# A change to a kernel

A Trainium2 kernel in raw Bass. Each change is traced through the code before it is run; then its result is given, and at the end why.

## The inputs

From the reference program:

~~~python
D_MODEL = 1024
BATCH = 1
SEQ = 512
DEPTH = 2
GRID_W = 64
CTX_LEN = 256
HEAD_DIM = 64
N_Q_HEADS = 8
N_KV_HEADS = 2
GQA_GROUP = N_Q_HEADS // N_KV_HEADS
ROPE_THETA = 10000.0
Q_BLOCK = 128
DN_HEADS = 4
DN_HEAD_DIM = 64
CONV_K = 5
HG_HEADS = 4
HG_HEAD_DIM = 64
CHUNK = 64
N_EXPERTS = 16
D_EXPERT = 1408
CAPACITY_FACTOR = 2
MOD_INIT = 0.5
ATTN_Q_W = N_Q_HEADS * HEAD_DIM
ATTN_KV_W = N_KV_HEADS * HEAD_DIM
DN_W = DN_HEADS * DN_HEAD_DIM
HG_W = HG_HEADS * HG_HEAD_DIM
IN_COLS = ATTN_Q_W + 2 * ATTN_KV_W + 4 * DN_W + 4 * DN_HEADS + 5 * HG_W
kernel_name = 'hybrid_prefix_dit_trunk'
_drawn_inputs = setup_inputs
def setup_inputs(seed: int = 0) -> dict:
    key = jax.random.key(seed)
    ks = jax.random.split(key, 20)
    f32 = jnp.float32
    def nrm(k, shape, scale):
        return jax.random.normal(k, shape, f32) * scale
    dt = jnp.exp(jax.random.uniform(ks[12], (DEPTH, 2, DN_HEADS), f32, math.log(1e-3), math.log(1e-1)))
    return {
        'x': nrm(ks[0], (BATCH, SEQ, D_MODEL), 1.0),
        'c': nrm(ks[1], (BATCH, D_MODEL), 1.0),
        'ctx': nrm(ks[2], (BATCH, CTX_LEN, D_MODEL), 1.0),
        'c_ctx': nrm(ks[3], (D_MODEL,), 1.0),
        'w_mod': nrm(ks[4], (DEPTH, D_MODEL, 6 * D_MODEL), MOD_INIT * D_MODEL ** -0.5),
        'b_mod': nrm(ks[5], (DEPTH, 6 * D_MODEL), 0.01),
        'w_in': nrm(ks[6], (DEPTH, D_MODEL, IN_COLS), D_MODEL ** -0.5),
        'w_out': nrm(ks[7], (DEPTH, D_MODEL, D_MODEL), D_MODEL ** -0.5),
        'attn_q_norm': 1.0 + nrm(ks[8], (DEPTH, HEAD_DIM), 0.1),
        'attn_k_norm': 1.0 + nrm(ks[9], (DEPTH, HEAD_DIM), 0.1),
        'dn_conv': nrm(ks[10], (DEPTH, CONV_K, 3 * DN_W), CONV_K ** -0.5),
        'dn_a_log': jnp.log(jax.random.uniform(ks[11], (DEPTH, 2, DN_HEADS), f32, 1.0, 16.0)),
        'dn_dt_bias': dt + jnp.log(-jnp.expm1(-dt)),
        'dn_norm': 1.0 + nrm(ks[13], (DEPTH, DN_HEAD_DIM), 0.1),
        'hg_lower_bounds': nrm(ks[14], (DEPTH, 2, HG_W), 0.1),
        'hg_norm': 1.0 + nrm(ks[15], (DEPTH, HG_HEAD_DIM), 0.1),
        'moe_router': nrm(ks[16], (DEPTH, D_MODEL, N_EXPERTS), D_MODEL ** -0.5),
        'moe_w_gate': nrm(ks[17], (DEPTH, N_EXPERTS, D_MODEL, D_EXPERT), D_MODEL ** -0.5),
        'moe_w_up': nrm(ks[18], (DEPTH, N_EXPERTS, D_MODEL, D_EXPERT), D_MODEL ** -0.5),
        'moe_w_down': nrm(ks[19], (DEPTH, N_EXPERTS, D_EXPERT, D_MODEL), D_EXPERT ** -0.5),
    }
def setup_inputs(seed=0):
    import zlib
    import numpy as np
    out = dict(_drawn_inputs(seed))
    spreads = {}
    factors = {'ctx': 2.798,
     'b_mod': 4.637,
     'attn_q_norm': 8.0,
     'attn_k_norm': 8.0,
     'dn_norm': 3.743,
     'hg_lower_bounds': 8.0,
     'hg_norm': 3.715}
    for name, (base, spread) in spreads.items():
        noise = np.random.default_rng([zlib.crc32(name.encode()), seed]).standard_normal(out[name].shape)
        drawn = base * np.exp(spread * noise) if base else spread * noise
        out[name] = jnp.asarray(drawn.astype(out[name].dtype))
    for name, factor in factors.items():
        out[name] = (out[name] * factor).astype(out[name].dtype)
    return out
~~~

## The kernel

This version passes the check below. Parts that the changes do not touch are left out, as marked.

~~~python
from contextlib import ExitStack
import concourse.bass as bass
from concourse import mybir
import numpy as np
F32 = mybir.dt.float32
F32R = mybir.dt.float32r
I32 = mybir.dt.int32
ACT = mybir.ActivationFunctionType
ALU = mybir.AluOpType
AX = mybir.AxisListType.X
P = 128
DEPTH, D = 2, 1024
CTX, LAT = 256, 512
TOK = CTX + LAT
NT, NT_CTX, NT_LAT = TOK // P, CTX // P, LAT // P
KT = D // P
# ... lines 17 to 25 left out
NE, FF = 16, 1408
FT = FF // P
CAP_L, CAP_C = 2 * LAT // NE, 2 * CTX // NE
CAP = CAP_L + CAP_C
EPS = 1e-6
GRID_W = 64
ROPE_THETA = 10000.0
GROUPS = [(0, 512, "T"), (512, 256, "T"), (768, 384, "C"), (1152, 384, "C"),
# ... lines 34 to 41 left out
def out_tiles(layer):
    return range(NT_CTX if layer == DEPTH - 1 else 0, NT)
# ... lines 44 to 55 left out
def constants():
# ... lines 57 to 92 left out
    row, col = (t // GRID_W).astype(np.float32), (t % GRID_W).astype(np.float32)
# ... lines 94 to 101 left out
        self.sem, self.per_layer = sem, per_layer
    def n(self, layer, count):
        return layer * self.per_layer + count
def trunk_program(nc, t):
    ctx = ExitStack()
    with ctx:
        def sb(name, shape, dt=F32):
            return ctx.enter_context(nc.sbuf_tensor(name, shape, dt))
        def sem(name, per_layer=0):
            return Signal(ctx.enter_context(nc.semaphore(name)), per_layer)
# ... lines 112 to 118 left out
        lbT = sb("lbT", [P, DEPTH, 4])
        omlT = sb("omlT", [P, DEPTH, 4])
# ... lines 121 to 146 left out
        def share(name, at, *dims, dt=F32R):
            n = int(np.prod(dims))
            assert at + n <= ARENA
            v = nc.alloc_sbuf_tensor_at(name, [P, n], dt, offset=arena_at + 4 * at)[:, :]
            if len(dims) == 1:
                return v
            names = "abcde"[:len(dims)]
            return v.rearrange(f"p ({' '.join(names)}) -> p {' '.join(names)}", **dict(zip(names, dims)))
        ps = ctx.enter_context(nc.psum_tensor("ps", [P, 8, 512], F32))
        def view(at, *dims):
            n = int(np.prod(dims))
            assert at + n <= ARENA
            v = arena[:, at:at + n]
            if len(dims) == 1:
                return v
            names = "abcde"[:len(dims)]
            return v.rearrange(f"p ({' '.join(names)}) -> p {' '.join(names)}", **dict(zip(names, dims)))
# ... lines 164 to 175 left out
        dz = view(23600, NT, 272)
        hgc = view(25232, 6, TOK)
        hgt = view(29840, NT, 512)
        ycat = view(32912, NT, D)
# ... lines 180 to 222 left out
        gu = [share(f"gu{i}", 2 * FF * i, 2, FF, dt=F32) for i in range(4)]
        down = view(11264, FT, D)
        hT2 = view(11264, KT, TOK)
# ... lines 226 to 237 stand in the diff
        Gm = view(40096, NT, CAP)
        w_slot = view(40672, 1)
# ... lines 240 to 306 left out
        vnw = sem("vnw", 12)
        avm = sem("avm", 12)
# ... lines 309 to 315 stand in the diff
        zmul = sem("zmul", 24)
        hgram = sem("hgram", 28)
# ... lines 318 to 325 left out
        hstate = sem("hstate", 2)
        hout = sem("hout", 12)
# ... lines 328 to 335 stand in the diff
        wov = sem("wov", 12)
        logit = sem("logit", 1)
# ... lines 338 to 351 left out
        wta = sem("wta", 16)
        guld = [sem(f"guld{i}", 64 * 16) for i in range(4)]
# ... lines 354 to 359 stand in the diff
        dfree = sem("dfree", 48)
        h_a = sem("h_a", 48)
        h_v = sem("h_v", 48)
# ... lines 363 to 401 left out
        def sync_program(sp):
            for layer in range(DEPTH):
                for g, (src, n) in enumerate(loads(layer)):
                    k = layer * LOADS + g
# ... lines 406 to 413 stand in the diff
                            sp.dma_start(modrow[r:r + 1, :], t["b_mod"][layer:layer + 1, :]).then_inc(bmod.sem, 16)
                    sp.dma_start(wst[k % WRING][:, :, 0:n], src.rearrange("(f p) n -> p f n", p=P)) \
                        .then_inc(wload[k % WRING].sem, 16)
                sp_experts(sp, layer)
            sp.wait_ge(scv.sem, scv.n(DEPTH - 1, 1 + NE * 2 * len(out_tiles(DEPTH - 1))))
            sp.dma_start(t["out"][0].rearrange("(i p) d -> p i d", p=P), x[:, NT_CTX:NT, :]).then_inc(s_out.sem, 16)
            sp.wait_ge(s_out.sem, 16)
        def scalar_program(act):
# ... lines 422 to 437 left out
            for dst, src in ins:
                act.dma_start(dst, src).then_inc(s_in.sem, 16)
            act.wait_ge(s_rowsT.sem, 1)
            nc.scalar.activation(rowsT[:, :], ps[:, 7, 0:84], ACT.Copy).then_inc(s_cond.sem, 1)
            nc.scalar.activation(condT[:, :], ps[:, 7, 68:84], ACT.Silu).then_inc(s_cond.sem, 1)
# ... lines 443 to 453 left out
        def act_norm(act, layer, which):
            act.wait_ge(s_in.sem, 16 * N_IN)
            if which == 1:
                act.wait_ge(wov.sem, wov.n(layer, 2 * len(out_tiles(layer))))
# ... lines 458 to 476 left out
        def act_proj(act, layer):
            for u, (g, kind, a, seg, n) in enumerate(proj_units()):
# ... lines 479 to 483 left out
                src = ps[:, u % 6, 0:n]
                c0 = GROUPS[g][0]
# ... lines 486 to 516 left out
        def pe_mod(pe, layer):
# ... lines 518 to 532 left out
            for m, part in enumerate((0, 1, 3, 4)):
                for f in range(KT):
                    c0 = part * D + f * P
# ... lines 536 to 538 left out
        def pe_norm(pe, layer, which):
            for f in range(KT):
                if f == 0:
                    pe.wait_ge(normed.sem, normed.n(layer, 6 * which + 6))
                if f >= 3:
                    evacuated = (hT_a, hT_v)[(f - 3) % 2]
                    pe.wait_ge(evacuated.sem, evacuated.n(layer, 4 * which + (f - 3) // 2 + 1))
                b = 2 * (f % 3)
                for i in range(NT):
                    bank, c0 = (b, i * P) if i < NT_CTX else (b + 1, (i - NT_CTX) * P)
                    src = (xn if which == 0 else xn2)[:, i, f * P:(f + 1) * P]
                    ins = nc.tensor.transpose(ps[:, bank, c0:c0 + P], src, ident)
                ins.then_inc(normT.sem, 1)
        def pe_proj(pe, layer):
# ... lines 553 to 556 left out
            for u, (g, kind, a, seg, n) in enumerate(units):
# ... lines 558 to 561 left out
                for f in range(KT):
                    out = ps[:, u % 6, 0:n]
                    if kind == "T":
                        lhs, rhs = hT[:, f, a * P:(a + 1) * P], w[:, f, 0:n]
                    else:
                        c0 = (0, CTX)[seg]
                        lhs, rhs = w[:, f, a * P:(a + 1) * P], hT[:, f, c0:c0 + n]
# ... lines 569 to 602 left out
        def dve_mod(dve, layer):
            dve.wait_ge(bmod.sem, bmod.n(layer, 32))
            for g in range(N_MOD):
                dve.wait_ge(modmm.sem, modmm.n(layer, g + 1))
                row = modrow[0:2, g * 512:(g + 1) * 512]
                part = g // 2
# ... lines 609 to 614 left out
            for m in range(4):
                src = ps[:, 6, 16 * m:16 * m + 16].rearrange("p (f v) -> p f v", v=2)
# ... lines 617 to 640 left out
        def dve_attention(dve, layer):
# ... lines 642 to 653 left out
            for i in range(NT):
                src = qk[:, i, 0:512].rearrange("p (k j d) -> p k j d", k=2, d=HD)
# ... lines 656 to 658 left out
                src = qk[:, i, 512:640].rearrange("p (k d) -> p k d", d=HD)
# ... lines 660 to 665 left out
            for i in range(NT_LAT):
# ... lines 667 to 670 left out
                for half in range(2):
                    src = q.rearrange("p (a b h d) -> p a b h d", b=2, h=2, d=16)[:, :, :, 1 - half, :]
# ... lines 673 to 702 left out
            def conv_step(n):
# ... lines 704 to 707 left out
                else:
                    dve.wait_ge(conv.sem, conv.n(layer, n - 5))
                    ins = nc.vector.scalar_tensor_tensor(convout[:, j, :], convin[:, j, k:k + 772], w,
                                                         convout[:, j, :], ALU.mult, ALU.add)
                ins.then_inc(conv.sem, 1)
            row_max(0)
# ... lines 714 to 719 stand in the diff
                if u >= 1:
                    finish(u - 1)
            finish(attn_units(layer) - 1)
        def act_attention(act, layer):
            for p in range(5):
# ... lines 725 to 727 left out
                nc.scalar.activation(qkT[:, p, 512:768], ps[:, b + 1, 0:256], ACT.Copy).then_inc(qktev.sem, 1)
# ... lines 729 to 738 left out
            for u in range(attn_units(layer)):
# ... lines 740 to 746 left out
                nc.scalar.activation(probT[u % 2][:, 0:na * P], ps[:, 4, 0:na * P], ACT.Copy).then_inc(pt_a.sem, 1)
        def pe_attention(pe, layer):
# ... lines 749 to 759 left out
            def scores(u):
# ... lines 761 to 764 left out
                part = slice(kv * HD, (kv + 1) * HD)
# ... lines 766 to 807 left out
        def dve_deltanet(dve, layer):
# ... lines 809 to 832 left out
            for d in range(2):
# ... lines 834 to 846 left out
                for i in range(NT):
                    link(nc.vector.tensor_tensor(Dm[:, i], Dm[:, i], mask_bc(causal), ALU.mult))
                    dve.wait_ge(gram.sem, gram.n(layer, base + i + 1))
                    for hb in range(2):
                        bank = 2 * (i % 3) + hb
                        src = ps[:, bank, 0:256].rearrange("p (b k t) -> p b k t", b=2, k=2)
# ... lines 853 to 860 left out
                for level in range(LEVELS):
# ... lines 862 to 872 left out
                    for i in range(NT):
# ... lines 874 to 881 left out
                        else:
                            dve.wait_ge(trm.sem, trm.n(layer, 30 * d + 6 * (level - 1) + i + 1))
                            if level < LEVELS - 1:
                                v = TR[:, i].rearrange("p a h t -> p (a h t)")
                                src = ps[:, i, :]
                            else:
                                v = TR[:, i, 1].rearrange("p h t -> p (h t)")
                                src = ps[:, i, 256:512]
# ... lines 890 to 907 left out
                for n in range(NCH - 1):
                    dve.wait_ge(step.sem, step.n(layer, 11 * d + n + 1))
                    nc.vector.tensor_tensor(S[:, seq[n + 1], :, :],
                                            ps[:, 4 + n % 2, 0:128].rearrange("p (b v) -> p b v", b=2),
                                            Uc[:, seq[n], :, :], ALU.add).then_inc(stepv.sem, 1)
                outs = list(out_tiles(layer))
                base_o = len(outs) * d
                def fresh_values(i):
                    dve.wait_ge(zmm.sem, zmm.n(layer, base_o + outs.index(i) + 1))
                    for hb in range(2):
                        bank = 2 * (i % 2) + hb
                        src = ps[:, bank, 0:256].rearrange("p (k b t) -> p k b t", k=2, b=2)
# ... lines 920 to 929 left out
                def outputs(i):
# ... lines 931 to 933 left out
                    src = ps[:, 4 + i % 2, 0:256]
                    if d == 0:
                        nc.vector.tensor_tensor(yd, ot, src, ALU.add).then_inc(outv.sem, 1)
                    else:
                        link(nc.vector.tensor_tensor(ot, ot, src, ALU.add))
                        nc.vector.tensor_tensor(yd, yd, ot, ALU.add).then_inc(outv.sem, 1)
                for i in outs:
                    fresh_values(i)
                    if i > outs[0]:
# ... lines 943 to 955 stand in the diff
                oh = ycat[:, i, c0:c0 + 256].rearrange("p (h d) -> p h d", d=HD)
                nc.vector.tensor_tensor(oh, oh, head_bc(rs[:, 4 * i:4 * i + 4]), ALU.mult)
                zh = z[:, i, :].rearrange("p (h d) -> p h d", d=HD)
                ins = nc.vector.tensor_tensor(zh, zh, mask_bc(w), ALU.mult)
            link(ins)
            link(nc.vector.tensor_tensor(o, o, z, ALU.mult))
        def act_gated(act, layer, which):
            act.wait_ge(go_ss.sem, go_ss.n(layer, which + 1))
            link_act(nc.scalar.activation(rs[:, 0:24], ss2[:, 0:24], ACT.Ln))
            nc.scalar.activation(rs[:, 0:24], rs[:, 0:24], ACT.Exp, scale=-0.5).then_inc(go_rs.sem, 1)
        def act_deltanet(act, layer):
            for j in range(6):
                act.wait_ge(conv.sem, conv.n(layer, 24 + j + 1))
                nc.scalar.activation(convout[:, j, :], convout[:, j, :], ACT.Silu).then_inc(convact.sem, 1)
            nc.scalar.activation(bt[:, :, :], dz[:, :, 256:264], ACT.Exp, scale=-1.0).then_inc(gate_a.sem, 1)
# ... lines 971 to 975 left out
            for i in range(NT):
# ... lines 977 to 979 left out
                nc.scalar.activation(dt[:, i, 512:768], ps[:, b + 1, 0:256], ACT.Copy).then_inc(dtev.sem, 1)
# ... lines 981 to 991 left out
            for d in range(2):
                base = 6 * d
                if d == 1:
                    act.wait_ge(outv.sem, outv.n(layer, len(out_tiles(layer))))
# ... lines 996 to 1000 left out
                nc.scalar.activation(vke[:, :, :, 0:HD], dt[:, :, 512:768].rearrange("p i (h d) -> p i h d", d=HD),
                                     ACT.Copy).then_inc(vke_v.sem, 1)
                for level in range(1, LEVELS):
                    for i in range(NT):
# ... lines 1005 to 1009 left out
                        nc.scalar.activation(Um[:, i], ps[:, 6 + i % 2, 0:256].rearrange("p (h t) -> p h t", h=4),
                                             ACT.Copy).then_inc(uev.sem, 1)
# ... lines 1012 to 1015 left out
                for i in range(NT):
                    act.wait_ge(gmm.sem, gmm.n(layer, base + i + 1))
                    act.wait_ge(gev_v.sem, gev_v.n(layer, base + i + 1))
                    for par in range(2):
                        bank = 2 * (i % 2) + par
                        nc.scalar.activation(ykT[:, i, :, par, :], ps[:, bank, 0:128].rearrange("p (b t) -> p b t", b=2),
                                             ACT.Copy)
# ... lines 1023 to 1029 stand in the diff
            for i in range(NT):
                if i >= 3:
                    pe.wait_ge(dtev.sem, dtev.n(layer, i - 2))
                c0 = i * P if i < NT_CTX else i * P + 4
# ... lines 1034 to 1046 left out
            for d in range(2):
                base = 6 * d
                if d == 1:
                    pe.wait_ge(outv.sem, outv.n(layer, len(out_tiles(layer))))
# ... lines 1051 to 1169 left out
        def dve_hgrn(dve, layer):
            V = hgt[:, :, 0:256]
            for d in range(2):
                f = hgc[:, 2 + 2 * d:4 + 2 * d, :]
                if d == 0:
                    link(nc.vector.memset(reset, 1.0))
# ... lines 1176 to 1187 stand in the diff
                    ins = nc.vector.tensor_tensor_scan(Cc[:, j].rearrange("p c t -> p (c t)"),
                                                       reset.rearrange("p c t -> p (c t)"),
                                                       gpad[:, j].rearrange("p c t -> p (c t)"), 0.0, ALU.mult, ALU.add)
# ... lines 1191 to 1234 left out
                for n in range(14):
# ... lines 1236 to 1239 left out
                    if n == 2:
                        dve.wait_ge(er_a.sem, er_a.n(layer, d + 1))
                        qd, kd = (ED, ER) if d == 0 else (ER, ED)
                        nc.vector.tensor_tensor(qd, qd, hgc[:, 0:2, :], ALU.mult)
                        nc.vector.tensor_tensor(kd, kd, kk, ALU.mult).then_inc(qe_v.sem, 1)
# ... lines 1245 to 1250 stand in the diff
                for n in range(NCH - 1):
                    for pair in range(2):
# ... lines 1253 to 1259 left out
                for n, i in enumerate(outs):
                    dve.wait_ge(hout.sem, hout.n(layer, len(outs) * d + n + 1))
                    y = ycat[:, i, 768:1024]
                    for hb in range(2):
                        dst = y.rearrange("p (b h t) -> p b h t", b=2, h=2)[:, :, hb, :]
                        src = ps[:, 2 * (i % 2) + hb, 0:128].rearrange("p (b t) -> p b t", b=2)
                        if d == 0:
                            ins = nc.vector.tensor_copy(dst, src)
                        else:
                            ins = nc.vector.tensor_tensor(dst, dst, src, ALU.add)
# ... lines 1270 to 1275 stand in the diff
            for d in range(2):
                f = hgc[:, 2 + 2 * d:4 + 2 * d, :]
                if d == 1:
# ... lines 1279 to 1285 stand in the diff
                ins.then_inc(g_a.sem, 1)
                off = 1 - d
# ... lines 1288 to 1299 left out
                for i in range(NT):
                    act.wait_ge(kett.sem, kett.n(layer, 6 * d + i + 1))
                    nc.scalar.activation(ket[:, i, :], ps[:, 6 + i % 2, 0:256], ACT.Copy).then_inc(ketev.sem, 1)
                for i in range(NT):
                    act.wait_ge(umh.sem, umh.n(layer, 6 * d + i + 1))
                    for par in range(2):
                        ins = nc.scalar.activation(Uh[:, 2 * i + par, :, :],
# ... lines 1307 to 1313 stand in the diff
                for n in range(14):
                    level, j = divmod(n, 2)
# ... lines 1316 to 1352 left out
                for n, i in enumerate(outs):
                    if n >= 2:
                        pe.wait_ge(houtv.sem, houtv.n(layer, len(outs) * d + n - 1))
# ... lines 1356 to 1364 left out
                                                   start=True, stop=True)
                    ins.then_inc(hout.sem, 1)
# ... lines 1367 to 1377 stand in the diff
                ins.then_inc(yt.sem, 1)
            for n in range(4):
                v, half = divmod(n, 2)
                if n >= 2:
# ... lines 1382 to 1389 stand in the diff
                    u = len(outs) * g + n
                    if u >= 6:
                        pe.wait_ge(wov.sem, wov.n(layer, u - 5))
                    for f in range(KT):
                        ins = nc.tensor.matmul(ps[:, u % 6, :], lhsT=yT[:, f, i * P:(i + 1) * P], rhs=w[:, f, :],
                                               start=(f == 0), stop=(f == KT - 1))
                    ins.then_inc(wo.sem, 1)
# ... lines 1397 to 1403 stand in the diff
                nc.scalar.activation(yT[:, f, c0:512], ps[:, b, c0:512], ACT.Copy)
                nc.scalar.activation(yT[:, f, 512:768], ps[:, b + 1, 0:256], ACT.Copy).then_inc(yt_a.sem, 1)
            for n in range(4):
                v, half = divmod(n, 2)
                act.wait_ge(gbmm.sem, gbmm.n(layer, n + 1))
# ... lines 1409 to 1415 stand in the diff
                nc.vector.tensor_copy(yT[:, f, c0:512], ps[:, b, c0:512])
                nc.vector.tensor_copy(yT[:, f, 512:768], ps[:, b + 1, 0:256]).then_inc(yt_v.sem, 1)
            dve.wait_ge(gbev.sem, gbev.n(layer, 4))
            outs = list(out_tiles(layer))
            for u in range(2 * len(outs)):
# ... lines 1421 to 1427 left out
                nc.vector.tensor_tensor(xs, xs, otmp2[u % 2], ALU.add).then_inc(wov.sem, 1)
        def sp_experts(sp, layer):
            wg, wu, wd = t["moe_w_gate"], t["moe_w_up"], t["moe_w_down"]
# ... lines 1431 to 1439 stand in the diff
                r0, r1 = 4 * n, min(4 * n + 4, FT)
                src = wd[layer, bass.ds(e, 1), r0 * P:r1 * P, :].rearrange("e (r p) n -> p (e r) n", p=P)
                sp.dma_start(down[:, r0:r1, :], src).then_inc(dld[n].sem, 16)
            sp.wait_ge(wov.sem, wov.n(layer, 2 * len(out_tiles(layer))))
            for k in range(8):
                gate_up(0, k)
            sp.wait_ge(logit.sem, logit.n(layer, 1))
# ... lines 1447 to 1455 left out
        def expert_shape(layer):
            tiles = list(out_tiles(layer))
            seqs = [((NT_CTX, NT), CAP_L, 0), ((0, NT_CTX), CAP_C, CAP_L)][:1 if layer == DEPTH - 1 else 2]
# ... lines 1459 to 1464 stand in the diff
            for i in range(NT):
                for f in range(KT):
# ... lines 1467 to 1474 left out
            for i in range(NT):
                bank, c0 = (7, i * P) if i < NT_CTX else (5, (i - NT_CTX) * P)
# ... lines 1477 to 1479 left out
            def spread(e):
                pe.wait_ge(affm_v.sem, e + (affm_v.n(layer, 1)))
                nc.tensor.matmul(ps[:, 6, :], lhsT=ones16[:, :], rhs=affm[0:NE, CTX:TOK], start=True, stop=True)
                nc.tensor.matmul(ps[:, 7, 0:CTX], lhsT=ones16[:, :], rhs=affm[0:NE, 0:CTX], start=True, stop=True) \
                    .then_inc(bc_mm.sem, 1)
            def gather(e):
                pe.wait_ge(picked.sem, e + picked.n(layer, 1))
                for f in range(KT):
                    bank, c0 = 6 + f // 4, (f % 4) * P
# ... lines 1489 to 1502 left out
            def lo_ready(e, item):
                if item in POOL_ITEMS:
                    n = len(POOL_ITEMS)
                    pe.wait_ge(lo_p.sem, e * n + (layer * 16 * n + POOL_ITEMS.index(item) + 1))
                else:
                    n = 2 * KT - len(POOL_ITEMS)
                    pe.wait_ge(lo_v.sem, e * n + (layer * 16 * n + item + 1 - sum(p < item for p in POOL_ITEMS)))
            pe.sem_inc(scm.sem, 1)
            spread(0)
            gather(0)
# ... lines 1513 to 1537 stand in the diff
                    for ft in range(4 * b, min(4 * b + 4, FT)):
                        ins = nc.tensor.transpose(ps[:, b, (ft % 4) * CAP:(ft % 4 + 1) * CAP],
                                                  sg[0:CAP, ft * P:(ft + 1) * P], ident[0:CAP, 0:CAP])
                    ins.then_inc(htm.sem, 1)
                for n in range(3):
# ... lines 1543 to 1549 left out
                    ins.then_inc(dfree.sem, 1)
# ... lines 1551 to 1553 left out
                for u in range(2 * len(tiles)):
# ... lines 1555 to 1562 left out
                    for part, y in enumerate((ye_hi, ye_lo)):
                        ins = nc.tensor.matmul(ps[:, banks[u], :], lhsT=WT[0:rows_e, tiles[i], :],
                                               rhs=y[0:rows_e, half * 512:half * 512 + 512], start=(part == 0),
                                               stop=(part == 1))
                    ins.then_inc(scm.sem, 1)
# ... lines 1568 to 1573 stand in the diff
                for half in range(2):
                    act.wait_ge(gath.sem, e * 2 + gath.n(layer, half + 1))
# ... lines 1576 to 1582 left out
                for half in range(2):
                    act.wait_ge(xe_w.sem, e * 2 + xe_w.n(layer, half + 1))
                    fs = slice(4 * half, 4 * half + 4)
                    nc.scalar.activation(xsplit[:, fs, 0, 0:rows_e], xe[:, fs, 0:rows_e], ACT.Copy).then_inc(xe_a.sem, 1)
            def turned(e):
# ... lines 1588 to 1590 left out
                nc.scalar.activation(WT[0:rows_e, i0:4, :].rearrange("p i t -> p (i t)"),
                                     ps[0:rows_e, 3, i0 * P:4 * P], ACT.Copy)
                nc.scalar.activation(WT[0:rows_e, 4:6, :].rearrange("p i t -> p (i t)"), ps[0:rows_e, 4, 0:256], ACT.Copy)
# ... lines 1594 to 1613 stand in the diff
                    nc.scalar.activation(hTm[:, 4 * b:4 * b + nt, 0:rows_e],
                                         ps[:, b, 0:nt * CAP].rearrange("p (f c) -> p f c", c=CAP)[:, :, 0:rows_e],
                                         ACT.Copy).then_inc(hta.sem, 1)
# ... lines 1617 to 1621 left out
            with act.Fori(0, NE - 1) as e:
                expert(e, False)
# ... lines 1624 to 1629 stand in the diff
            link(nc.vector.memset(Gm, 0.0))
            dve.sem_inc(scv.sem, 1)
# ... lines 1632 to 1634 left out
            nc.vector.tensor_tensor(aff[:, :, 0:NE], lg, lmax[:, :].unsqueeze(2).broadcast_to([P, NT, NE]),
                                    ALU.subtract).then_inc(aff_v.sem, 1)
# ... lines 1637 to 1662 left out
            def choose(e):
                dve.wait_ge(bc_mm.sem, e + bc_mm.n(layer, 1))
                for i in tiles:
                    bank, hi, me = (7, NT_CTX, i) if i < NT_CTX else (6, NT_LAT, i - NT_CTX)
# ... lines 1667 to 1683 left out
            def gathered(e):
                dve.wait_ge(xe_a.sem, e * 2 + xe_a.n(layer, 2))
                nc.vector.tensor_tensor(xsplit[:, :, 1, 0:rows_e], xe[:, :, 0:rows_e],
                                        xsplit[:, :, 0, 0:rows_e].bitcast(F32), ALU.subtract).then_inc(xe_v.sem, 1)
            own_affinity(0)
            choose(0)
# ... lines 1690 to 1707 stand in the diff
                for half, cols in enumerate(halves_e):
                    nc.vector.scalar_tensor_tensor(ye[0:rows_e, cols], ps[0:rows_e, 3 + half, :], w_slot[0:rows_e, :],
                                                   gateM[0:rows_e, cols], ALU.mult, ALU.mult).then_inc(ye_v.sem, 1)
                for half, cols in enumerate(halves_e):
                    dve.wait_ge(ye_v.sem, e * 6 + (layer * 96 + half + 1))
                    nc.vector.tensor_copy(ye_hi[0:rows_e, cols], ye[0:rows_e, cols]).then_inc(ye_v.sem, 1)
                for half, cols in enumerate(halves_e):
                    dve.wait_ge(ye_v.sem, e * 6 + (layer * 96 + half + 3))
                    nc.vector.tensor_tensor(ye_lo[0:rows_e, cols], ye[0:rows_e, cols], ye_hi[0:rows_e, cols].bitcast(F32),
                                            ALU.subtract).then_inc(ye_v.sem, 1)
                for u in range(2 * len(tiles)):
# ... lines 1719 to 1723 left out
                    nc.vector.tensor_tensor(xs, xs, ps[:, banks[u], :], ALU.add).then_inc(scv.sem, 1)
        def pool_program(pool):
# ... lines 1726 to 1734 stand in the diff
        block.scalar(scalar_program)
        block.tensor(tensor_program)
# ... lines 1737 to 1754 left out
~~~

## The check

Each version is built for the chip and then run in the instruction-level simulator with its race detector on. The run must end, and the outputs must be finite and agree with the reference within bounds. A version can fail by a data race, a semaphore race, a deadlock, NaN or inf, wrong values, a read of memory that it has not written, or a refusal by the build. The simulator fills memory that was never written with NaN and refuses most reads of bytes that still belong to an earlier tile.

## Change 1, to the kernel above

~~~diff
--- before.py
+++ after.py
@@ -226,12 +226,13 @@
         xn2 = view(22528, NT, D)
         gu_lo = [share(f"gu_lo{i}", 2 * FF * i, 2, FF) for i in range(4)]
         gu_hi = [share(f"gu_hi{i}", 31616 + FF * i, FF) for i in range(4)]
-        xsplit = share("xsplit", 28672, KT, 2, CAP)
+        xsplits = [share("xsplit0", 28672, KT, 2, CAP), share("xsplit1", 28672, KT, 2, CAP_L)]
+        up_sum = view(37248, FF)
         sg = view(30208, FF)
         xe = view(30208, KT, CAP)
         hTm = view(37248, FT, CAP)
         ye = view(38304, D)
-        rjunk = view(38304, 512)
+        rjunk = view(38816, 512)
         ye_lo = share("ye_lo", 38304, D)
         ye_hi = share("ye_hi", 37248, D)
         WT = share("WT", 39328, NT, P)
@@ -309,7 +310,7 @@
         outv = sem("outv", 12)
         go_ss = sem("go_ss", 2)
         go_rs = sem("go_rs", 2)
-        f_v = sem("f_v", 2)
+        f_v = sem("f_v", 4)
         g_a = sem("g_a", 2)
         zsub = sem("zsub", 24)
         zexp = sem("zexp", 24)
@@ -328,8 +329,8 @@
         houtv = sem("houtv", 12)
         mixed = sem("mixed", 1)
         yt = sem("yt", 8)
-        yt_a = sem("yt_a", 4)
-        yt_v = sem("yt_v", 4)
+        yt_a = sem("yt_a", 6)
+        yt_v = sem("yt_v", 2)
         gbmm = sem("gbmm", 4)
         gbev = sem("gbev", 4)
         wo = sem("wo", 12)
@@ -354,6 +355,10 @@
         dld = [sem(f"dld{i}", 16 * 16) for i in range(3)]
         gufree = sem("gufree", 256)
         hi_a = sem("hi_a", 256)
+        gate_lo = sem("gate_lo")
+        gate_sum = sem("gate_sum")
+        up_lo = sem("up_lo")
+        up_sums = sem("up_sums")
         lo_v = sem("lo_v", 16 * (2 * KT - len(POOL_ITEMS)))
         lo_p = sem("lo_p", 16 * len(POOL_ITEMS))
         xe_w = sem("xe_w", 34)
@@ -406,8 +411,12 @@
                     if k >= WRING:
                         sp.wait_ge(wfree.sem, k - WRING + 1)
                     if g == N_MOD + len(GROUPS):
-                        sp.wait_ge(mixed.sem, mixed.n(layer, 1))
-                    if g == 0:
+                        sp.wait_ge(houtv.sem, houtv.n(layer, 2 * len(out_tiles(layer))))
+                    if layer and g < 2:
+                        sp.wait_ge(gufree.sem, gufree.n(layer - 1, 256))
+                        if g == 1:
+                            sp.wait_ge(dfree.sem, dfree.n(layer - 1, 48))
+                    if g == 2:
                         if layer:
                             sp.wait_ge(scv.sem, scv.n(layer - 1, 193))
                         for r in range(2):
@@ -714,6 +723,10 @@
             for u in range(attn_units(layer)):
                 if u < 30:
                     conv_step(u)
+                if u < 4:
+                    f = hgc[:, 2 + u, :]
+                    nc.vector.tensor_scalar(f, f, omlT[:, layer, u:u + 1], lbT[:, layer, u:u + 1], ALU.mult, ALU.add) \
+                        .then_inc(f_v.sem, 1)
                 if u + 1 < attn_units(layer):
                     row_max(u + 1)
                 evacuate(u)
@@ -943,13 +956,14 @@
                         outputs(i - 1)
                 outputs(NT - 1)
                 dve.wait_ge(outv.sem, outv.n(layer, base_o + len(outs)))
-            dve_gated(dve, layer, 0, 512, dz[:, :, 0:256])
-        def dve_gated(dve, layer, which, c0, z):
+        def dve_squares(dve, layer, which, c0):
             o = ycat[:, :, c0:c0 + 256]
             link(nc.vector.tensor_tensor(sqg, o, o, ALU.mult))
             link(nc.vector.tensor_reduce(ss[:, 0:24], sqg.rearrange("p i (h d) -> p (i h) d", d=HD), AX, ALU.add))
             nc.vector.tensor_scalar(ss2[:, 0:24], ss[:, 0:24], 1.0 / HD, EPS, ALU.mult, ALU.add) \
                 .then_inc(go_ss.sem, 1)
+        def dve_gated(dve, layer, which, c0, z):
+            o = ycat[:, :, c0:c0 + 256]
             dve.wait_ge(go_rs.sem, go_rs.n(layer, which + 1))
             w = small[:, layer, (2 + which) * HD:(3 + which) * HD]
             for i in range(NT):
@@ -1023,7 +1037,6 @@
                         ins = nc.scalar.activation(Uc[:, 2 * i + par, :, :],
                                                    ps[:, bank, 256:384].rearrange("p (b t) -> p b t", b=2), ACT.Copy)
                     ins.then_inc(gev_a.sem, 1)
-            act_gated(act, layer, 0)
         def pe_deltanet(pe, layer):
             pe.wait_ge(attn_y.sem, attn_y.n(layer, attn_units(layer)))
             pe.wait_ge(convact.sem, convact.n(layer, 6))
@@ -1176,12 +1189,7 @@
                     link(nc.vector.memset(reset[:, :, 0:1], 0.0))
                 nc.vector.memset(gpad[:, :, :, 0:1], 0.0)
                 link(nc.vector.memset(Ah, 0.0))
-                for j in range(2):
-                    n = 2 * d + j
-                    ins = nc.vector.tensor_scalar(f[:, j, :], f[:, j, :], omlT[:, layer, n:n + 1],
-                                                  lbT[:, layer, n:n + 1], ALU.mult, ALU.add)
-                ins.then_inc(f_v.sem, 1)
-                dve.wait_ge(f_v.sem, f_v.n(layer, d + 1))
+                dve.wait_ge(f_v.sem, f_v.n(layer, 4))
                 nc.vector.tensor_scalar(kk, f, -1.0, 1.0, ALU.mult, ALU.add)
                 dve.wait_ge(g_a.sem, g_a.n(layer, d + 1))
                 for j in range(2):
@@ -1245,6 +1253,10 @@
                     if n >= 1:
                         place(n - 1)
                 place(13)
+                if d == 0:
+                    dve_squares(dve, layer, 0, 512)
+                else:
+                    dve_gated(dve, layer, 0, 512, dz[:, :, 0:256])
                 seq = order(d)
                 link(nc.vector.memset(Sh[:, seq[0], :, :], 0.0))
                 dve.wait_ge(uhev.sem, uhev.n(layer, 6 * d + 6))
@@ -1270,6 +1282,7 @@
                     link(ins)
                     nc.vector.tensor_tensor(y, y, ps[:, 4 + i % 2, 0:256], ALU.add).then_inc(houtv.sem, 1)
                 dve.wait_ge(houtv.sem, houtv.n(layer, len(outs) * (d + 1)))
+            dve_squares(dve, layer, 1, 768)
             dve_gated(dve, layer, 1, 768, hgt[:, :, 256:512])
             nc.vector.memset(ss[:, 60:61], 0.0).then_inc(mixed.sem, 1)
         def act_hgrn(act, layer):
@@ -1279,7 +1292,7 @@
                     act.wait_ge(houtv.sem, houtv.n(layer, len(out_tiles(layer))))
                 else:
                     act.wait_ge(outv.sem, outv.n(layer, 2 * len(out_tiles(layer))))
-                act.wait_ge(f_v.sem, f_v.n(layer, d + 1))
+                act.wait_ge(f_v.sem, f_v.n(layer, 4))
                 for j in range(2):
                     ins = nc.scalar.activation(gpad[:, j, :, 1:CHUNK + 1],
                                                f[:, j, :].rearrange("p (c t) -> p c t", c=NCH), ACT.Ln)
@@ -1307,7 +1320,7 @@
                                                    ps[:, 2 * (i % 2) + par, 0:128].rearrange("p (b t) -> p b t", b=2),
                                                    ACT.Copy)
                     ins.then_inc(uhev.sem, 1)
-            act_gated(act, layer, 1)
+                act_gated(act, layer, d)
         def pe_hgrn(pe, layer):
             pe.wait_ge(outv.sem, outv.n(layer, 2 * len(out_tiles(layer))))
             for d in range(2):
@@ -1367,11 +1380,11 @@
                 pe.wait_ge(houtv.sem, houtv.n(layer, len(outs) * (d + 1)))
         def pe_out(pe, layer):
             outs = list(out_tiles(layer))
-            pe.wait_ge(mixed.sem, mixed.n(layer, 1))
             for f in range(KT):
+                if f == 6:
+                    pe.wait_ge(mixed.sem, mixed.n(layer, 1))
                 if f >= 3:
-                    evacuated = (yt_a, yt_v)[(f - 3) % 2]
-                    pe.wait_ge(evacuated.sem, evacuated.n(layer, (f - 3) // 2 + 1))
+                    pe.wait_ge(yt_a.sem, yt_a.n(layer, f - 2))
                 for i in outs:
                     ins = nc.tensor.transpose(ps[:, 2 * (f % 3) + i // 4, (i % 4) * P:(i % 4 + 1) * P],
                                               ycat[:, i, f * P:(f + 1) * P], ident)
@@ -1382,8 +1395,8 @@
                     pe.wait_ge(gbev.sem, gbev.n(layer, n - 1))
                 nc.tensor.matmul(ps[:, 6 + n % 2, :], lhsT=sel2[:, v, :], rhs=gates[:, 0, half * 512:half * 512 + 512],
                                  start=True, stop=True).then_inc(gbmm.sem, 1)
-            pe.wait_ge(yt_a.sem, yt_a.n(layer, 4))
-            pe.wait_ge(yt_v.sem, yt_v.n(layer, 4))
+            pe.wait_ge(yt_a.sem, yt_a.n(layer, 6))
+            pe.wait_ge(yt_v.sem, yt_v.n(layer, 2))
             for g in range(2):
                 w = staged(pe, layer, N_MOD + len(GROUPS) + g)
                 for n, i in enumerate(outs):
@@ -1397,7 +1410,7 @@
                 pe.wait_ge(wo.sem, wo.n(layer, len(outs) * (g + 1)))
                 pe.sem_inc(wfree.sem, 1)
         def act_out(act, layer):
-            for f in range(0, KT, 2):
+            for f in range(6):
                 act.wait_ge(yt.sem, yt.n(layer, f + 1))
                 b = 2 * (f % 3)
                 c0 = out_tiles(layer)[0] * P
@@ -1409,7 +1422,7 @@
                 nc.scalar.activation(gbc[:, v, half * 512:half * 512 + 512], ps[:, 6 + n % 2, :], ACT.Copy) \
                     .then_inc(gbev.sem, 1)
         def dve_out(dve, layer):
-            for f in range(1, KT, 2):
+            for f in range(6, KT):
                 dve.wait_ge(yt.sem, yt.n(layer, f + 1))
                 b = 2 * (f % 3)
                 c0 = out_tiles(layer)[0] * P
@@ -1431,9 +1444,10 @@
             def gate_up(e, k):
                 if k >= 4 or not isinstance(e, int) or e > 0:
                     sp.wait_ge(gufree.sem, e * 16 + (layer * 256 + 2 * k - 6))
-                for m, w in enumerate((wg, wu)):
-                    src = w[layer, bass.ds(e, 1), k * P:(k + 1) * P, :].rearrange("e p n -> p (e n)")
-                    sp.dma_start(gu[k % 4][:, m, :], src).then_inc(guld[k % 4].sem, 16)
+                for part in range(2):
+                    m, row = divmod(2 * k + part, KT)
+                    src = (wg, wu)[m][layer, bass.ds(e, 1), row * P:(row + 1) * P, :].rearrange("e p n -> p (e n)")
+                    sp.dma_start(gu[k % 4][:, part, :], src).then_inc(guld[k % 4].sem, 16)
             def downs(e, n):
                 if not isinstance(e, int) or e > 0:
                     sp.wait_ge(dfree.sem, e * 3 + (layer * 48 + n - 2))
@@ -1459,6 +1473,8 @@
             return tiles, seqs, sum(cap for _, cap, _ in seqs)
         def pe_experts(pe, layer):
             tiles, seqs, rows_e = expert_shape(layer)
+            stacked = False
+            xsplit = xsplits[int(stacked)]
             banks = SCATTER_BANKS[2 * len(tiles)]
             pe.wait_ge(hT_a.sem, hT_a.n(layer, 8))
             pe.wait_ge(hT_v.sem, hT_v.n(layer, 8))
@@ -1513,25 +1529,31 @@
             turn_choice(0)
             with pe.Fori(0, NE) as e:
                 for item in range(2 * KT):
-                    k, m = divmod(item, 2)
+                    m, row = divmod(item, KT)
+                    slot, part = item // 2 % 4, item % 2
                     if item == 0:
                         pe.wait_ge(xe_v.sem, e + xe_v.n(layer, 1))
-                    if item == 1:
+                    if item == 4:
                         pe.wait_ge(scv.sem, e * len(banks) + scv.n(layer, 1))
+                        spread(e + 1)
+                    if item == KT:
                         pe.wait_ge(wta.sem, e + wta.n(layer, 1))
-                    if item == 2:
-                        spread(e + 1)
                     pe.wait_ge(hi_a.sem, e * 16 + (layer * 256 + item + 1))
-                    for n_pass, (x_part, w_part) in enumerate(((0, gu_hi[item % 4]), (1, gu_hi[item % 4]),
-                                                               (0, gu_lo[k % 4][:, m, :]))):
-                        if n_pass == 2:
+                    hi, lo = gu_hi[item % 4], gu_lo[slot][:, part, :]
+                    if stacked:
+                        both = xsplit[:, row].rearrange("p s c -> p (s c)")
+                        passes = [(both, hi), (both, lo)]
+                    else:
+                        passes = [(xsplit[:, row, 0], hi), (xsplit[:, row, 1], hi), (xsplit[:, row, 0], lo)]
+                    for n_pass, (lhs, w_part) in enumerate(passes):
+                        if n_pass == len(passes) - 1:
                             lo_ready(e, item)
                         for b in range(3):
                             n = min(512, FF - 512 * b)
-                            ins = nc.tensor.matmul(ps[0:rows_e, 3 * m + b, 0:n], lhsT=xsplit[:, k, x_part, 0:rows_e],
+                            ins = nc.tensor.matmul(ps[0:lhs.shape[-1], 3 * m + b, 0:n], lhsT=lhs,
                                                    rhs=w_part[:, 512 * b:512 * b + n],
-                                                   start=(k == 0 and n_pass == 0),
-                                                   stop=(k == KT - 1 and n_pass == 2))
+                                                   start=(row == 0 and n_pass == 0),
+                                                   stop=(row == KT - 1 and n_pass == len(passes) - 1))
                     ins.then_inc(gufree.sem, 1)
                 for b in range(3):
                     pe.wait_ge(h_v.sem, e * 3 + (layer * 48 + b + 1))
@@ -1568,6 +1590,8 @@
                 pe.wait_ge(scv.sem, e * len(banks) + scv.n(layer, 1 + banks.index(5)))
         def act_experts(act, layer):
             tiles, seqs, rows_e = expert_shape(layer)
+            stacked = False
+            xsplit = xsplits[int(stacked)]
             act.wait_ge(aff_v.sem, aff_v.n(layer, 1))
             nc.scalar.activation(aff[:, :, 0:NE], aff[:, :, 0:NE], ACT.Exp).then_inc(aff_a.sem, 1)
             def gathered(e):
@@ -1594,20 +1618,37 @@
                 nc.scalar.activation(w_slot[0:rows_e, :], ps[0:rows_e, 4, 256:257], ACT.Copy).then_inc(wta.sem, 1)
             def hi_parts(e, items):
                 for item in items:
-                    k, m = divmod(item, 2)
-                    if m == 0:
+                    k, part = divmod(item, 2)
+                    if part == 0:
                         act.wait_ge(guld[k % 4].sem, e * 64 + (layer * 1024 + 32 * (k // 4 + 1)))
                     if layer or item > 3 or not isinstance(e, int):
                         act.wait_ge(gufree.sem, e * 16 + (layer * 256 + max(item - 3, 0)))
-                    nc.scalar.activation(gu_hi[item % 4], gu[k % 4][:, m, :], ACT.Copy).then_inc(hi_a.sem, 1)
+                    nc.scalar.activation(gu_hi[item % 4], gu[k % 4][:, part, :], ACT.Copy).then_inc(hi_a.sem, 1)
             def expert(e, is_last):
                 turned(e)
-                hi_parts(e, range(4, 2 * KT))
-                act.wait_ge(gufree.sem, e * 16 + (layer * 256 + 16))
+                hi_parts(e, range(4, 12))
+                act.wait_ge(gufree.sem, e * 16 + (layer * 256 + KT))
+                cols = [slice(512 * b, min(512 * b + 512, FF)) for b in range(3)]
+                if stacked:
+                    for b in range(3):
+                        n = cols[b].stop - cols[b].start
+                        nc.scalar.activation(sg[0:CAP_L, cols[b]], ps[CAP_L:2 * CAP_L, b, 0:n], ACT.Copy) \
+                            .then_inc(gate_lo.sem, 1)
+                    hi_parts(e, range(12, 13))
                 for b in range(3):
-                    n = min(512, FF - 512 * b)
-                    nc.scalar.activation(sg[0:rows_e, 512 * b:512 * b + n], ps[0:rows_e, b, 0:n], ACT.Silu) \
-                        .then_inc(h_a.sem, 1)
+                    n = cols[b].stop - cols[b].start
+                    src = ps[0:rows_e, b, 0:n]
+                    if stacked:
+                        act.wait_ge(gate_sum.sem, e * 3 + (b + 1))
+                        src = sg[0:rows_e, cols[b]]
+                    nc.scalar.activation(sg[0:rows_e, cols[b]], src, ACT.Silu).then_inc(h_a.sem, 1)
+                hi_parts(e, range(13 if stacked else 12, 16))
+                if stacked:
+                    act.wait_ge(gufree.sem, e * 16 + (layer * 256 + 16))
+                    for b in range(3):
+                        n = cols[b].stop - cols[b].start
+                        nc.scalar.activation(up_sum[0:CAP_L, cols[b]], ps[CAP_L:2 * CAP_L, 3 + b, 0:n], ACT.Copy) \
+                            .then_inc(up_lo.sem, 1)
                 for b in range(3):
                     act.wait_ge(htm.sem, e * 3 + (layer * 48 + b + 1))
                     nt = min(4, FT - 4 * b)
@@ -1624,6 +1665,8 @@
             expert(NE - 1, True)
         def dve_experts(dve, layer):
             tiles, seqs, rows_e = expert_shape(layer)
+            stacked = False
+            xsplit = xsplits[int(stacked)]
             banks = SCATTER_BANKS[2 * len(tiles)]
             nc.vector.memset(aff[:, :, NE:NE + 1], 0.0)
             nc.vector.memset(rk[:, :, :], 0.0)
@@ -1690,18 +1733,36 @@
             gathered(0)
             with dve.Fori(0, NE) as e:
                 own_affinity(e + 1)
+                cols = [slice(512 * b, min(512 * b + 512, FF)) for b in range(3)]
                 for item in range(2 * KT):
                     if item in POOL_ITEMS:
                         continue
-                    k, m = divmod(item, 2)
+                    k, part = divmod(item, 2)
                     dve.wait_ge(hi_a.sem, e * 16 + (layer * 256 + item + 1))
-                    nc.vector.tensor_tensor(gu_lo[k % 4][:, m, :], gu[k % 4][:, m, :], gu_hi[item % 4].bitcast(F32),
-                                            ALU.subtract).then_inc(lo_v.sem, 1)
+                    nc.vector.tensor_tensor(gu_lo[k % 4][:, part, :], gu[k % 4][:, part, :],
+                                            gu_hi[item % 4].bitcast(F32), ALU.subtract).then_inc(lo_v.sem, 1)
+                    if stacked and item == 11:
+                        for b in range(3):
+                            n = cols[b].stop - cols[b].start
+                            dve.wait_ge(gate_lo.sem, e * 3 + (b + 1))
+                            nc.vector.tensor_tensor(sg[0:CAP_L, cols[b]], sg[0:CAP_L, cols[b]], ps[0:CAP_L, b, 0:n],
+                                                    ALU.add).then_inc(gate_sum.sem, 1)
+                dve.wait_ge(gufree.sem, e * 16 + (layer * 256 + 16))
+                if stacked:
+                    for b in range(3):
+                        n = cols[b].stop - cols[b].start
+                        dve.wait_ge(up_lo.sem, e * 3 + (b + 1))
+                        nc.vector.tensor_tensor(up_sum[0:CAP_L, cols[b]], up_sum[0:CAP_L, cols[b]],
+                                                ps[0:CAP_L, 3 + b, 0:n], ALU.add).then_inc(up_sums.sem, 1)
                 for b in range(3):
-                    n = min(512, FF - 512 * b)
+                    n = cols[b].stop - cols[b].start
+                    up = ps[0:rows_e, 3 + b, 0:n]
+                    if stacked:
+                        dve.wait_ge(up_sums.sem, e * 3 + (b + 1))
+                        up = up_sum[0:rows_e, cols[b]]
                     dve.wait_ge(h_a.sem, e * 3 + (layer * 48 + b + 1))
-                    nc.vector.tensor_tensor(sg[0:rows_e, 512 * b:512 * b + n], sg[0:rows_e, 512 * b:512 * b + n],
-                                            ps[0:rows_e, 3 + b, 0:n], ALU.mult).then_inc(h_v.sem, 1)
+                    nc.vector.tensor_tensor(sg[0:rows_e, cols[b]], sg[0:rows_e, cols[b]], up, ALU.mult) \
+                        .then_inc(h_v.sem, 1)
                 choose(e + 1)
                 dve.wait_ge(dfree.sem, e * 3 + (layer * 48 + 3))
                 halves_e = [slice(512 * half, 512 * half + 512) for half in range(2)]
@@ -1726,9 +1787,9 @@
             for layer in range(DEPTH):
                 with pool.Fori(0, NE) as e:
                     for item in POOL_ITEMS:
-                        k, m = divmod(item, 2)
+                        k, part = divmod(item, 2)
                         pool.wait_ge(hi_a.sem, e * 16 + (layer * 256 + item + 1))
-                        nc.gpsimd.tensor_tensor(gu_lo[k % 4][:, m, :], gu[k % 4][:, m, :], gu_hi[item % 4].bitcast(F32),
+                        nc.gpsimd.tensor_tensor(gu_lo[k % 4][:, part, :], gu[k % 4][:, part, :], gu_hi[item % 4].bitcast(F32),
                                                 ALU.subtract).then_inc(lo_p.sem, 1)
         block = ctx.enter_context(nc.Block())
         block.sync(sync_program)
~~~

### Trace

1. Hunks in order.
- Arena: `xsplits[0]` at 28672 (old `xsplit` place), `xsplits[1]`, `up_sum`; `rjunk` moves to 38816.
- `f_v` goes to 4 per layer, `yt_a` to 6, `yt_v` to 2; four new semaphores.
- `sync_program`: out-projection loads wait on `houtv`; layer 1 loads 0 and 1 wait on `gufree`/`dfree`; the `scv` wait and `b_mod` load move to `g == 2`.
- `dve_attention` gains four in-place writes of `hgc[:, 2+u]`.
- `dve_gated` is split; `act_gated` moves into the hgrn loop.
- `pe_out`, `act_out`, `dve_out`: new split of f.
- Experts: all gate rows, then all up rows; `stacked = False` everywhere; `passes` use the full width of `xsplit`.

2. Arena. CAP_L = 64, CAP_C = 32, CAP = 96. `xsplits[0]` is 8\*2\*96 = 1536 words, 28672 to 30208, where `sg` starts. `up_sum` is only touched under `stacked`. `rjunk` now ends at 39328, where `WT` starts. It still lies in `ye`/`ye_lo`, only the other half. Its users are left out; the scatter adds of the previous expert end DVE's loop body, so `ye_lo` has been read before the next trip's DVE work.

3. `f_v`. Four increments per layer, and both waits use `f_v.n(layer, 4)`: 4, then 8. `omlT[:, layer, u:u + 1]` with u = 0..3 covers the old `n = 2 * d + j`. Is `hgc` complete at attention? `row_max(0)` comes first; it depends on scores, which use `qkT`, evacuated by `act_attention`. If ACT also evacuates `hgc` in `act_proj`, which is left out, FIFO order on ACT closes this. The old wait also held ACT's `gpad` write: for d = 1 that is still held by `houtv.n(layer, len(outs))`, after DVE's scan. For d = 0 it is held by `outv`; DVE's column-0 memset of `gpad` touches other columns.

4. Gating. DVE d=0: `dve_squares(0)` gives `go_ss` 1. ACT at the end of d=0 waits for 1, writes `rs`, gives `go_rs` 1. DVE in d=1 waits for that in `dve_gated(0)`. `dve_squares(1)` gives `go_ss` 2 after both directions; ACT's second `act_gated` gives `go_rs` 2. No cycle: ACT's wait in d=0 follows `uhev`, and DVE issued the squares before waiting on `uhev`. `ss2` is rewritten only after DVE passed `go_rs` 1. `ycat[:, :, 512:768]` is complete through the `outv` wait ending `dve_deltanet`. Whether hgrn scratch covers `dz` (23600 to 25232) or `sqg` is in left-out views; the printed ones, `hgc` from 25232 and `hgt` from 29840, do not cover `dz`.

5. Output projection. f = 0..3 is attention, 4 and 5 DeltaNet, 6 and 7 hgrn. PE ends `pe_hgrn` on `houtv` of d=1, which DVE raises after `dve_gated(0)`, so f = 0..5 may be turned; `mixed` is awaited at f == 6. Banks 2\*(f%3) recur every three: f=3 waits `yt_a` 1 (f=0 evacuated), f=6 waits 4 (f=3), f=7 waits 5 (f=4). ACT makes six increments, DVE two, matching 6 and 2. ACT reaches `act_out` after `act_gated(1)`, which depends on DVE only. ACT now writes `yT` while DVE may still read `hgt`; the place of `yT` is left out.

6. Loads. The `houtv` wait is 12 in layer 0 and 12 + 8 = 20 in layer 1, both reached. For layer 1, g = 0 waits for `gufree` 256. `gu_lo[i]` shares bytes with `gu[i]`, and PE is the last reader after ACT, DVE and Pool, so that region is free. g = 1 also waits for `dfree` 48, the last reads of `down`. Ring offsets are left out. `b_mod` arrives at g = 2 after `scv` 193, and DVE still waits `bmod` 32.

7. Does layer 1's `pe_mod` now write PSUM that DVE is still adding from? The loads of groups 0 and 1 are no longer held by `scv` 193. PE's expert trip ends on a wait for `scv` at `1 + banks.index(5)`, the same guard that allows item 0 of the next expert to write banks 0 to 2 at once. If the first two mod groups use such banks it holds; their banks are left out. Group 2 is again behind `scv`.

8. Expert order. Item = m\*8 + row. DMA: `divmod(2 * k + part, KT)` gives k=0 rows 0 and 1 of gate, k=4 rows 0 and 1 of up. Slot k%4 gets two transfers of 16, so 32 per visit and 64 per expert, as the waits count. PE reads `gu_lo[item // 2 % 4][:, part]`, and DVE and Pool write the same slot and part. Refill at k=4 waits for `gufree` 2, items 0 and 1.

9. PSUM. Items 0 to 7 write banks 0 to 2, items 8 to 15 banks 3 to 5. Item 4 waits for all previous scatter adds before `spread(e + 1)` writes banks 6 and 7; item 8 waits `wta`, so ACT has evacuated banks 3 and 4. Items 1 to 3 formerly touched banks 3 to 5 in part; now only banks 0 to 2, like item 0. ACT's Silu waits for `gufree` 8 and reads banks 0 to 2 while PE fills 3 to 5: different banks, which the Trainium skill's PSUM page allows. DVE's multiply now has its own `gufree` 16 wait, replacing the order that `h_a` used to carry.

10. Deadlock at the ring? ACT makes high parts to item 11, waits `gufree` 8, does Silu, then item 12, which needs `gufree` 9. PE's items 8 to 11 already have `hi_a`, and DVE and Pool follow `hi_a`. No wait closes a loop. `sg` overlays `xe`: DVE's read of `xe` raised `xe_v`, which PE awaited at item 0, so `gufree` 8 covers it.

11. Width. `xsplit[:, row, 0]` is 96 columns, where the old code took `0:rows_e`. In layer 0 rows_e is 96. In layer 1 it is 64, yet PE reads 96 columns and writes PSUM partitions 0 to 95. Are columns 64 to 95 unwritten? Layer 0 wrote those bytes, and layer 1's `hgc` (to 29840) and `hgt` reuse them with finite numbers, ordered before PE by `mixed`. Do the extra rows reach a result? Each stationary column feeds only its own output partition; Silu, the multiply and `ye` use `0:rows_e`. All six PSUM banks are guarded as whole banks, so the extra partitions add no conflict. The transpose of `sg[0:CAP, ...]` read stale rows already and gets nothing from these PSUM rows.

12. The riskiest printed access is this 96-wide read in layer 1, closed by `ps[0:rows_e, b, 0:n]` in the consumer and by the bytes having been written earlier. What remains are overlays in left-out views (`yT`, `sqg`, the weight ring) and the banks of `pe_mod`. No printed line shows a fault, so the forecast is a pass, with a data race as the main alternative.

Verdict before the run: it passes the check (chance of passing: 73 in 100).

### Result

The version read memory that it had not written, or went out of bounds.

~~~text
RuntimeError: Attempt to read data for sbuf tensor xsplit0_62 (id: 52) accessed memory that's potentially conflicting with
  - arena_49 (line 146, 
~~~

## Trying a fix

The message, cut after "(line 146, ", reports a read of xsplit0 over bytes that conflict with the arena; line 146 belongs to the arena tensor. Trace step 11 names the likely read but clears it wrongly. CAP is 96, while rows_e is 64 in layer 1. ACT and DVE fill only `0:rows_e` of each xsplit block, but the new `passes` give PE `xsplit[:, row, 0]` and `xsplit[:, row, 1]`, all 96 columns. Between the layers `hgc` and `hgt`, views of the arena, cover words 28672 to 30208. Columns 64 to 95 therefore last belonged to the arena, and finite leftovers or unused output rows do not make reading them legal. The old operand stopped at rows_e. The read must be cut there again, in all three passes. Filling the columns instead would add useless writes. The `stacked` branch never runs.

~~~diff
--- before.py
+++ after.py
@@ -1545,5 +1545,6 @@
                         passes = [(both, hi), (both, lo)]
                     else:
-                        passes = [(xsplit[:, row, 0], hi), (xsplit[:, row, 1], hi), (xsplit[:, row, 0], lo)]
+                        x_hi, x_lo = xsplit[:, row, 0, 0:rows_e], xsplit[:, row, 1, 0:rows_e]
+                        passes = [(x_hi, hi), (x_lo, hi), (x_hi, lo)]
                     for n_pass, (lhs, w_part) in enumerate(passes):
                         if n_pass == len(passes) - 1:
~~~

Both stationary operands now end at rows_e, exactly what ACT and DVE write through xsplit, and `lhs.shape[-1]` makes the PSUM output 96 rows in layer 0 and 64 in layer 1, as the consumers read. No semaphore count and no space total changes. If the fault arose at layer 1's experts, most other hunks had already run. A race or wrong values in the rest of layer 1 could still have been hidden, so a pass is likely but not certain. Chance of passing: 88 in 100.

The patched version passed the check.

The pass confirms the cause: with both operands bounded by `0:rows_e`, the refused read is gone, and it was the only thing that failed the check. The patch cures the fault and gives up nothing, since layer 0 still reads all 96 columns and no wait was added. It was not run on a chip. The other hunks passed only together, and the `stacked` branches stayed unrun.

## Why change 1 failed

The rule comes from the check's statement and the message: most reads under the old name of bytes rewritten under another tensor's name are refused, and this matmul operand's read is one of them. Before the change the bound in `xsplit[:, k, x_part, 0:rows_e]` kept each read to what was written. On a chip (not run) the printed code shows no harm: by `lhsT.T @ rhs` (the Trainium skill's TensorE page) the extra columns feed only partitions 64 to 95.

The trace in hindsight. Step 11 went wrong. It reached the right place, "PE reads 96 columns" where only 64 are written in layer 1, and even named `hgc` and `hgt` as the later writers. It then asked whether the stale numbers were finite and reached a result, and closed on "Layer 0 wrote those bytes". That tests for NaN and wrong values, not for ownership.

`xsplit0` is its own tensor, made by `share` through `alloc_sbuf_tensor_at`, while `hgc` is a slice of `arena` made by `view`. Row 0, part 0, columns 64 to 95 are words 28736 to 28767, inside `hgc[:, 4, :]` (28304 to 29072), which `dve_attention` rewrites in layer 1 at u = 2. With the ACT write to `xsplit[:, fs, 0, 0:rows_e]`, this showed the refusal before the run.

The comparison in step 11 with `sg[0:CAP, ...]` does not help either: `sg` is a `view`, so its stale rows are read under the `arena` name. Step 12 repeated the error, giving "the bytes having been written earlier" as a closing reason. Its "No printed line shows a fault" was therefore false: the diff's `passes` line, read against the `0:rows_e` writes, shows it. The patched version changes only the operands of that line.

To carry over. When a change drops a slice bound from an operand in overlaid memory, compare the read's width with the writes under that same tensor name for every layer shape; for most reads, finite leftovers written under another name do not satisfy this check.
